# A change to a kernel

A Trainium2 kernel in raw Bass. Each change is traced through the code before it is run; then its result is given, and at the end why.

## The inputs

From the reference program:

~~~python
D_MODEL = 1024
BATCH = 1
SEQ = 256
DEPTH = 2
D_MIX = D_MODEL
CONV_CH = D_MIX // 2
SGU_CH = D_MIX - CONV_CH
CONV_GROUPS = 8
SGU_HEADS = 4
SGU_HEAD_DIM = SGU_CH // SGU_HEADS
CONV_WIDTH = 31
CHUNK = 128
D_IN = 2 * CONV_CH + 2 * SGU_CH
D_FF = 2816
N_EXPERTS = 8
TOP_K = 2
N_DENSE = (DEPTH + 1) // 2
N_MOE = DEPTH // 2
EPS = 1e-6
DEPTH_2 = 1
N_META = 16
BLOCK = 128
PAD = BLOCK - N_META
HEAD_DIM = 64
SB_HEADS = 8
SB_WIDTH = SB_HEADS * HEAD_DIM
SWA_Q_HEADS = 16
SWA_KV_HEADS = 2
SWA_GROUP = SWA_Q_HEADS // SWA_KV_HEADS
SWA_WIDTH = SWA_Q_HEADS * HEAD_DIM
SWA_KV_WIDTH = SWA_KV_HEADS * HEAD_DIM
WINDOW = 128
ROPE_THETA = 10000.0
RMS_EPS = 1e-6
SPLITS = (SB_WIDTH, SB_WIDTH, SB_WIDTH, SWA_WIDTH, SWA_KV_WIDTH, SWA_KV_WIDTH, SB_WIDTH, SWA_WIDTH, D_MODEL, D_MODEL)
IN_COLS = sum(SPLITS)
_drawn_inputs = setup_inputs
def setup_inputs(seed=0):
    out = dict(first_inputs(seed))
    for name, value in second_inputs(seed + 1).items():
        if name != "x":
            out[name + "_2"] = value
    return out
def setup_inputs(seed=0):
    import zlib
    import numpy as np
    out = dict(_drawn_inputs(seed))
    spreads = {}
    factors = {'conv_nb': 3.478,
     'sgu_nb': 3.863,
     'norm_gain_2': 7.977,
     'attn_sinks_2': 8.0,
     'final_norm_gain_2': 2.707}
    for name, (base, spread) in spreads.items():
        noise = np.random.default_rng([zlib.crc32(name.encode()), seed]).standard_normal(out[name].shape)
        drawn = base * np.exp(spread * noise) if base else spread * noise
        out[name] = __import__('jax').numpy.asarray(drawn.astype(out[name].dtype))
    for name, factor in factors.items():
        out[name] = (out[name] * factor).astype(out[name].dtype)
    return out
~~~

## The kernel

This version passes the check below. Parts that the changes do not touch are left out, as marked.

~~~python
import numpy as np
import concourse.bass as bass
from concourse import mybir
F32 = mybir.dt.float32
F32R = mybir.dt.float32r
BF16 = mybir.dt.bfloat16
I32 = mybir.dt.int32
ALU = mybir.AluOpType
ACT = mybir.ActivationFunctionType
AX = mybir.AxisListType
P = 128
T = 256
NB = T // P
D = 1024
KT = D // P
# ... lines 16 to 20 left out
FF = 2816
FT = FF // P
NE = 8
EPS = 1e-6
ITEMS = NE + (2 * T) // (P + 1)
NEG = -1e30
RAWS, SPLITS = 4, 3
RAWSB = 3
# ... lines 29 to 36 stand in the diff
BCH_IN, BCH_SB, BCH_SW, BCH_OUT = 20, 2, 4, 4
Q2W = 320
META = 16
HD = 64
# ... lines 41 to 44 left out
O_SBQ, O_SBK, O_SBV, O_SWQ = 0, 512, 1024, 1536
# ... lines 46 to 49 left out
def constants():
    i = np.arange(P)
    ident = np.eye(P)
    iota = np.tile(i[None, :], (P, 1))
    small = np.concatenate([ident, iota], 1)
# ... lines 55 to 63 left out
    mix = np.concatenate([causal, centre, mean8.reshape(P, -1), spread8.reshape(P, -1)], 1)
    before = (i[:, None] < i[None, :]).astype(float)
    e = np.arange(NE)
    earlier = np.tile((e[None, :] < e[:, None]).astype(float).reshape(1, -1), (P, 1))
    route = np.concatenate([before, np.ones((P, P)), earlier, np.tile(e[None, :], (P, 1))], 1)
# ... lines 69 to 74 left out
    half = HD // 2
    inv = np.float32(10000.0) ** (-np.arange(half, dtype=np.float32) / half)
    def angles(pos):
        a = pos.astype(np.float32)[:, None] * inv.astype(np.float32)[None, :]
        c, s = np.cos(a), np.sin(a)
        return np.concatenate([c, c], 1), np.concatenate([-s, s], 1)
    parts = [upto, -np.ones((P, P)), sbmask, np.concatenate([meta, own], 1), np.concatenate([prev, own], 1)]
# ... lines 82 to 89 stand in the diff
    def nbytes(shape, dt):
        return (int(np.prod(shape[1:])) * size[dt] + 31) // 32 * 32
    def place(name, shape, dt, cursor=None):
        cur = at if cursor is None else cursor
        t = nc.alloc_sbuf_tensor_at(name, list(shape), dt, offset=cur[0])
        cur[0] += nbytes(shape, dt)
        return t
    ring_at = at[0]
    raw = place("raw", [P, RAWS, SLOT], F32)
    high = place("high", [P, SPLITS, SLOT], F32R)
    low = place("low", [P, SPLITS, SLOT], F32R)
# ... lines 101 to 107 left out
    xT_hi = place("xT_hi", [P, KT, T], F32R)
    xT_lo = place("xT_lo", [P, KT, T], F32R)
    gain = place("gain", [P, D], F32)
    small = place("small", [P, 2 * P], F32)
    ident, iota = small[:, 0:P], small[:, P:2 * P]
    eps = place("eps", [P, 1], F32)
# ... lines 114 to 122 stand in the diff
    assert R0 + 56320 <= nc.sbuf_usable_end, (R0, nc.sbuf_usable_end)
    xn = nc.alloc_sbuf_tensor_at("xn", [P, NB, D], F32, offset=R0)
    cur = [R0 + 8192]
# ... lines 126 to 151 left out
    cur = [R0]
# ... lines 153 to 156 left out
    cur = [R0]
    eT_hi = place("eT_hi", [P, FT, P], F32R, cur)
    eT_lo = place("eT_lo", [P, FT, P], F32R, cur)
    eh = place("eh", [P, FF], F32, cur)
# ... lines 161 to 170 stand in the diff
    earlier = croute[:, 2 * P:2 * P + NE * NE].rearrange("p (a b) -> p a b", a=NE)
    number = croute[:, 2 * P + NE * NE:]
    router = place("router", [P, KT, NE], F32, cur)
    router_hi = place("router_hi", [P, KT, NE], F32R, cur)
    router_lo = place("router_lo", [P, KT, NE], F32R, cur)
    assert cur[0] <= nc.sbuf_usable_end
    cur = [R0 + 22528]
# ... lines 178 to 181 left out
    chosen = place("chosen", [P, NB, NE], F32, cur)
    top = place("top", [P, NB], F32, cur)
    share = place("share", [P, NB, NE], F32, cur)
    total = place("total", [P, NB], F32, cur)
    place_in = place("place_in", [P, NB, NE], F32, cur)
    crowd = place("crowd", [P, NE], F32, cur)
    crowds = place("crowds", [P, NE, NE], F32, cur)
# ... lines 189 to 195 stand in the diff
    mT_lo = place("mT_lo", [P, KT, P], F32R, spare)
    swqT_at = [spare[0] - 8192]
# ... lines 198 to 200 left out
    cur = [R0]
# ... lines 202 to 221 left out
    cur = [work]
# ... lines 223 to 237 left out
    cur = [gates_at]
# ... lines 239 to 243 left out
    ps = nc.alloc_psum_tensor("ps", [P, 8, 512], F32)
    TP = (4, 5)
    DOWN = (6, 7, 0, 1)
    def f(t):
        return t.bitcast(F32)
    def sem(name):
        return nc.alloc_semaphore(name)
    w_landed = [sem(f"w_landed{s}") for s in range(RAWS)]
    hi_made, lo_made, w_used = sem("hi_made"), sem("lo_made"), sem("w_used")
    wb_landed = [sem(f"wb_landed{s}") for s in range(RAWSB)]
# ... lines 254 to 260 stand in the diff
    sumsq_made = [sem(f"sumsq_made{b}") for b in range(NB)]
# ... lines 262 to 281 left out
    router_hi_made, router_lo_made = sem("router_hi_made"), sem("router_lo_made")
# ... lines 283 to 300 stand in the diff
    def mixer_source(l, j):
        if j < 8:
            q, kh = Z_ORDER[j // 2], j % 2
# ... lines 304 to 313 left out
    wg_v = a["moe_wg"].rearrange("l e (t p) n -> (l e) p t n", p=P)
    wu_v = a["moe_wu"].rearrange("l e (t p) n -> (l e) p t n", p=P)
# ... lines 316 to 325 stand in the diff
    def slot_view(ring, s, rows, width, kt=None):
        return ring[:, s, 0:rows * width].rearrange("p (t n) -> p t n", t=rows)
    def load(sp, c, src):
        if c >= RAWS:
            sp.wait_ge(lo_made, c - RAWS + 1)
        rows, width = src.shape[1], src.shape[2]
        sp.dma_start(slot_view(raw, c % RAWS, rows, width), src).then_inc(w_landed[c % RAWS], 16)
    def load_item(sp, i, j, src):
        sp.wait_ge(lo_made, chunk(i, j - RAWS + 1))
        rows, width = src.shape[1], src.shape[2]
# ... lines 336 to 360 left out
    def three(out, xh, xl, wh, wl, first, last):
        nc.tensor.matmul(out, xh, wh, start=first, stop=False)
        nc.tensor.matmul(out, xh, wl, start=False, stop=False)
        return nc.tensor.matmul(out, xl, wh, start=False, stop=last)
    def row_product(hT, lT, tiles, s, acc_of, blocks, first, last, rings=None, done=None):
        hr, lr = rings or (high, low)
        wh, wl = (slot_view(r, s, len(tiles), D) for r in (hr, lr))
# ... lines 368 to 380 left out
        for n, t in enumerate(tiles):
            for b in range(blocks):
# ... lines 383 to 393 stand in the diff
    xm_landed, meta_sum, meta_std, meta_made = sem("xm_landed"), sem("meta_sum"), sem("meta_std"), sem("meta_made")
# ... lines 395 to 414 left out
    META_TILES = {1: (192, 320, 0), 2: (0, 320, 128), 3: (0, 320, 448), 4: (0, 256, 768), 8: (0, 256, 1024)}
    META_ORDER = sorted(META_TILES)
    SBO, SWO = O_SBQ, O_SWQ
# ... lines 418 to 433 left out
    def second_loads(sp, n_items):
# ... lines 435 to 438 left out
        for c in range(BCH_IN + BCH_SB + BCH_SW + BCH_OUT):
# ... lines 440 to 448 left out
            sp.dma_start(slot_view(rawb, c % RAWSB, src.shape[1], src.shape[2]), src).then_inc(wb_landed[c % RAWSB], 16)
        for b in range(NB):
            sp.wait_ge(xn_made, 2 * NORMS - 1 + b)
# ... lines 452 to 460 stand in the diff
        pool.wait_ge(second_landed, 32)
        pool.tensor_copy(sbm[:, :], csec[:, 2 * P:3 * P]).then_inc(masks_made, 1)
        pool.tensor_copy(swm[:, :, :], csec[:, 3 * P:7 * P].rearrange("p (b n) -> p b n", b=NB)).then_inc(masks_made, 1)
        pool.tensor_copy(identb[:, :], ident).then_inc(masks_made, 1)
    def second_scalar(act, n_items, prepare, norm_std, xt_high):
        steps = [0]
        def step(ins):
            steps[0] += 1
            ins.then_inc(act_steps, 1)
            act.wait_ge(act_steps, steps[0])
        made = [0]
        def high_upto(c):
            while made[0] <= min(c, 29):
                c1 = made[0]
                act.wait_ge(wb_landed[c1 % RAWSB], 16 * (c1 // RAWSB + 1))
                if c1 >= SPLITS:
                    act.wait_ge(bw_used, c1 - SPLITS + 1)
                n = words_b(c1)
# ... lines 479 to 485 stand in the diff
        nc.scalar.activation(xm_junk[:, :], xm[:, :], ACT.Square, accum_out=meta_s[:, 0:1]).then_inc(meta_sum, 1)
        act.wait_ge(meta_sum, 1)
        nc.scalar.activation(meta_s[:, 1:2], meta_s[:, 0:1], ACT.Sqrt, bias=eps[0:META, 0:1], scale=1.0 / D).then_inc(meta_std, 1)
# ... lines 489 to 614 left out
    def second_vector(dve, n_items, step, norm_sum, norm_apply, xt_low):
        made = [0]
        def low_upto(c):
            while made[0] <= min(c, 29):
                c1 = made[0]
                dve.wait_ge(bhi_made, c1 + 1)
                n = words_b(c1)
# ... lines 622 to 628 stand in the diff
        dve.wait_ge(meta_std, 1)
        dve.wait_ge(gain_b_landed, 16)
        step(nc.vector.reciprocal(meta_s[:, 2:3], meta_s[:, 1:2]))
        nc.vector.scalar_tensor_tensor(xm[:, :], xm[:, :], meta_s[:, 2:3], gain_b[0:META, :], ALU.mult, ALU.mult).then_inc(meta_made, 1)
# ... lines 633 to 642 left out
        for q in range(9):
            low_upto(q + 2)
            if q in META_TILES:
                lo, hi, to = META_TILES[q]
# ... lines 647 to 651 left out
        half = HD // 2
# ... lines 653 to 1021 left out
    with nc.Block() as block:
        @block.sync
        def _(sp):
            for b in range(NB):
                sp.dma_start(x[:, b, :], a["x"][0, b * P:b * P + P, :]).then_inc(x_landed[b], 16)
            sp.dma_start(gain[:, :], a["norm_mix"][0:1, :].to_broadcast([P, D])).then_inc(gain_landed[0], 16)
            sp.dma_start(small[:, :], a["c_small"]).then_inc(small_landed, 16)
            c = 0
            for l in range(2):
                for j in range(MIX_CHUNKS):
                    load(sp, c, mixer_source(l, j))
                    c += 1
                if l == 0:
# ... lines 1035 to 1045 stand in the diff
            with sp.Fori(NE, ITEMS) as i:
# ... lines 1047 to 1052 stand in the diff
        def _(pool):
            def load_gain(n, src):
                pool.wait_ge(xn_made, 2 * n)
                pool.dma_start(gain[:, :], src.to_broadcast([P, D])).then_inc(gain_landed[1], 16)
            def load_mix(l):
                rows = rows16[:, :]
                pool.dma_start(cmix[:, :], a["c_mix"]).then_inc(mix_landed, 16)
                pool.dma_start(rows[0:4, :], a["sgu_b"][l]).then_inc(mix_landed, 16)
                for n, name in enumerate(("conv_b", "conv_ng", "conv_nb")):
                    pool.dma_start(rows[4 + 4 * n:8 + 4 * n, :], a[name][l].rearrange("(t p) -> t p", p=P)).then_inc(mix_landed, 16)
# ... lines 1063 to 1091 left out
            pool.wait_ge(mix_landed, 16 * 18)
            diagonals(1)
# ... lines 1094 to 1099 stand in the diff
        def _(act):
            made = [0]
# ... lines 1102 to 1217 left out
            for b in range(NB):
                nc.scalar.activation(xn_hi[:, b, :], xn[:, b, :], ACT.Copy).then_inc(xs_hi, 1)
# ... lines 1220 to 1276 stand in the diff
            made = [0]
# ... lines 1278 to 1282 left out
            def step(ins):
                steps[0] += 1
                ins.then_inc(dve_steps, 1)
                dve.wait_ge(dve_steps, steps[0])
# ... lines 1287 to 1323 left out
            def mixer(l):
# ... lines 1325 to 1341 left out
                def conv(first_tap, last_tap):
                    for k in range(first_tap, last_tap):
                        for n, t in enumerate(DVE_TILES, base + len(DVE_TILES) * k):
# ... lines 1345 to 1349 left out
                            else:
                                dve.wait_ge(conv_step, n - len(DVE_TILES) + 1)
                                ins = nc.vector.scalar_tensor_tensor(yT[:, t, :], src, w, yT[:, t, :], ALU.mult, ALU.add)
# ... lines 1353 to 1371 left out
                for b in range(NB):
                    dve.wait_ge(sp_filled, 2 * l + b + 1)
                    dve.wait_ge(u_made, 2 * l + b + 1)
                    for hh in range(SH):
                        part = u[:, b, hh * P:hh * P + P]
                        ins = nc.vector.scalar_tensor_tensor(part, ps[:, b, hh * P:hh * P + P], cols[:, hh:hh + 1], part,
# ... lines 1378 to 1393 left out
                for m in range(2):
                    dve.wait_ge(rb_filled, 2 * l + m + 1)
                    dve.wait_ge(yc_made, 2 * l + m + 1)
                    nc.vector.tensor_tensor(yT[:, 2 * m:2 * m + 2, :], yT[:, 2 * m:2 * m + 2, :],
                                            ps[:, 3 - m, :].rearrange("p (t n) -> p t n", t=2), ALU.mult).then_inc(yn_made, 1)
                for m in range(2):
                    dve.wait_ge(cat_hi, 4 * l + 3 + m)
                    nc.vector.tensor_tensor(xT_lo[:, 2 * m:2 * m + 2, :], sq[:, 2 * m:2 * m + 2, :],
# ... lines 1402 to 1407 stand in the diff
                dve.wait_ge(x_landed[b], 16)
                norm_apply(0, xn, b)
# ... lines 1410 to 1415 left out
            for j in range(FFN_CHUNKS):
                low_upto(c0 + min(j + 2, FFN_CHUNKS + 1))
                if j < 16 and j % 2 == 1:
                    q = j // 2
                    for b in range(NB):
                        dve.wait_ge(w_used, MIX_CHUNKS + 2 * q + 2)
                        dve.wait_ge(silu_made, 2 * q + b + 1)
                        part = h[:, b, (q % 4) * TW:(q % 4) * TW + TW]
# ... lines 1424 to 1450 left out
            nc.vector.tensor_scalar(chosen[:, :, :], rank[:, :, :], 1.5, None, ALU.is_lt).then_inc(chosen_made, 1)
# ... lines 1452 to 1456 left out
            step(nc.vector.tensor_tensor(share[:, :, :], share[:, :, :],
                                         total[:, :].rearrange("p (b o) -> p b o", o=1).to_broadcast([P, NB, NE]), ALU.mult))
            dve.wait_ge(places_ready, 1)
            step(nc.vector.scalar_tensor_tensor(place_in[:, :, :], ps[:, 1, 0:NB * NE].rearrange("p (b e) -> p b e", b=NB), 1.0,
# ... lines 1461 to 1554 stand in the diff
                item(i, low_item)
            dve.wait_ge(routed, 1)
            n_items = dve.value_load(plan[0:1, 3:4], min_val=NE - 1, max_val=ITEMS - 1) + 1
# ... lines 1558 to 1567 stand in the diff
            def norm_transposes(n, tn, b):
# ... lines 1569 to 1728 left out
            nc.tensor.matmul(ps[:, 1, NE:2 * NE], before, chosen[:, 1, :], start=True, stop=False)
            nc.tensor.matmul(ps[:, 1, NE:2 * NE], ones, chosen[:, 0, :], start=False, stop=True)
            nc.tensor.matmul(ps[:, 1, 2 * NE:3 * NE], ones, chosen[:, 0, :], start=True, stop=False)
# ... lines 1732 to 1804 stand in the diff
            pe.wait_ge(routed, 1)
            n_items = pe.value_load(plan[0:1, 3:4], min_val=NE - 1, max_val=ITEMS - 1) + 1
# ... lines 1807 to 1815 stand in the diff
        "meta_tokens_2", "norm_gain_2", "w_in_2", "w_branch_sb_2", "w_branch_swa_2", "w_out_2", "attn_sinks_2",
# ... lines 1817 to 1831 left out
~~~

## The check

Each version is built for the chip and then run in the instruction-level simulator with its race detector on. The run must end, and the outputs must be finite and agree with the reference within bounds. A version can fail by a data race, a semaphore race, a deadlock, NaN or inf, wrong values, a read of memory that it has not written, or a refusal by the build. The simulator fills memory that was never written with NaN and refuses most reads of bytes that still belong to an earlier tile. The race detector takes semaphore waits and drains, with what follows from them, as order. Queue order serves between TensorE's matmuls and transposes, except in the row-tile case below; on another engine it does not order a compute instruction's write after an earlier compute instruction's read, whatever the distance. It also counts as data races, when nothing orders them, two engines on one PSUM bank and 32-partition quadrant, reads included; two matmuls from different row tiles of one tiling mode into one bank and quadrant; and two Pool instructions in which different Q7 cores both read or both write the same 16 partitions, the cores being counted from each operand's start partition. A wait on an engine's compute instruction covers its earlier compute instructions. Most reads of SBUF or PSUM bytes last written under another tensor's name are refused, padding included.

## Change 1, to the kernel above

~~~diff
--- before.py
+++ after.py
@@ -29,8 +29,10 @@
 SLOT = 3072
 MIX_CHUNKS = 12
 FFN_CHUNKS = 24
-GW = 704
 TW = 352
+HALF = FF // 2
+HT = FT // 2
+PIECES = ((0, 512), (512, 1024), (1024, HALF))
 LAYER_CHUNKS = MIX_CHUNKS + FFN_CHUNKS
 MOE0 = LAYER_CHUNKS + MIX_CHUNKS
 SLOTB = 2560
@@ -82,8 +84,9 @@
     for pos in (META + i, META + P + i, i):
         parts += angles(pos)
     second = np.concatenate(parts, 1)
+    zero = np.zeros((1, D))
     return {k: np.ascontiguousarray(v, dtype=np.float32) for k, v in
-            dict(c_small=small, c_mix=mix, c_route=route, c_second=second).items()}
+            dict(c_small=small, c_mix=mix, c_route=route, c_second=second, c_zero=zero).items()}
 def model_program(nc, a, out):
     at = [((nc.sbuf_base + 63) // 64) * 64]
     size = {F32: 4, F32R: 4, I32: 4, BF16: 2}
@@ -114,9 +117,9 @@
     sumsq = place("sumsq", [P, NB], F32)
     std = place("std", [P, NB], F32)
     rstd = place("rstd", [P, NB], F32)
-    items = place("items", [P, ITEMS + 1, 4], F32)
-    now = place("now", [P, 2], F32)
-    gates_now = place("gates_now", [P, 2], F32)
+    row_of = place("row_of", [P, 2, NB], F32)
+    row_idx = place("row_idx", [P, 2, NB], I32)
+    row_gate = place("row_gate", [P, 2, NB], F32)
     unused = place("unused", [P, 24], F32)
     plan = place("plan", [P, 4], I32)
     R0 = at[0]
@@ -161,10 +164,19 @@
     xn_hi = place("xn_hi", [P, NB, D], F32R, cur)
     xn_lo = place("xn_lo", [P, NB, D], F32R, cur)
     pick = place("pick", [P, NB, P], F32R, cur)
-    drop = place("drop", [P, NB, P], F32R, cur)
     assert cur[0] <= nc.sbuf_usable_end, cur
-    xe_hi, eo_hi = (xT_hi[:, 4 * n:4 * n + 4, :].rearrange("p a b -> p (a b)") for n in range(2))
-    xe_lo, eo_lo = (xT_lo[:, 4 * n:4 * n + 4, :].rearrange("p a b -> p (a b)") for n in range(2))
+    xe_hi = xT_hi[:, 0:4, :].rearrange("p a b -> p (a b)")
+    xe_lo = xT_lo[:, 0:4, :].rearrange("p a b -> p (a b)")
+    cur = [R0 + 33792]
+    second_at = [cur[0]]
+    xg = place("xg", [P, D], F32, cur)
+    eo = place("eo", [P, D], F32, cur)
+    y_first = place("y_first", [P, NB, D], F32, cur)
+    y_second = place("y_second", [P, NB, D], F32, second_at)
+    assert cur[0] <= nc.sbuf_usable_end, cur
+    xs = nc.dram_tensor("xs", ((ITEMS + 1) * P, D), F32, kind="Internal").ap()
+    ys = nc.dram_tensor("ys", (ITEMS * P, D), F32, kind="Internal").ap()
+    xs_v, ys_v = (t.rearrange("(i p) n -> i p n", p=P) for t in (xs, ys))
     cur = [nc.sbuf_usable_end // 32 * 32 - 2112]
     croute = place("croute", [P, 2 * P + NE * NE + NE], F32, cur)
     before, ones = croute[:, 0:P], croute[:, P:2 * P]
@@ -189,7 +201,11 @@
     crowd_at = place("crowd_at", [P, NE], F32, cur)
     which = place("which", [P, 3, NE], F32, cur)
     planf = place("planf", [P, 4], F32, cur)
-    dots = place("dots", [P, 3, 5, NE], F32, cur)
+    dots = place("dots", [P, 3, NE], F32, cur)
+    over = place("over", [P, NB, NE], F32, cur)
+    shift = place("shift", [P, NE], F32, cur)
+    dest = place("dest", [P, NB, NE], F32, cur)
+    same = place("same", [P, NB, NE], F32, cur)
     assert cur[0] <= R0 + 22528 + 11264, cur
     meta_kv = place("meta_kv", [P, 1280], F32, spare)
     mT_hi = place("mT_hi", [P, KT, P], F32R, spare)
@@ -254,7 +270,7 @@
     bhi_made, blo_made, bw_used = sem("bhi_made"), sem("blo_made"), sem("bw_used")
     x_landed = [sem(f"x_landed{b}") for b in range(NB)]
     gain_landed = [sem("gain0_landed"), sem("gain_landed")]
-    region_free = sem("region_free")
+    region_free, pool_steps = sem("region_free"), sem("pool_steps")
     small_landed, gain_b_landed = sem("small_landed"), sem("gain_b_landed")
     mix_landed, route_landed, second_landed = sem("mix_landed"), sem("route_landed"), sem("second_landed")
     eps_made = sem("eps_made")
@@ -283,18 +299,26 @@
     logits_ready, logit_made, expo_made = sem("logits_ready"), sem("logit_made"), sem("expo_made")
     chosen_made, places_ready, routed = sem("chosen_made"), sem("places_ready"), sem("routed")
     xs_hi, xs_lo = sem("xs_hi"), sem("xs_lo")
-    now_made, pick_made = sem("now_made"), sem("pick_made")
+    pick_made, rows_made = sem("pick_made"), sem("rows_made")
+    g0_filled, g0_hi, g0_freed = sem("g0_filled"), sem("g0_hi"), sem("g0_freed")
+    xs_zero, xs_landed, xg_landed = sem("xs_zero"), sem("xs_landed"), sem("xg_landed")
+    eo_made, eo_landed, y_landed, moe_added = sem("eo_made"), sem("eo_landed"), sem("y_landed"), sem("moe_added")
     tp_filled, tp_hi, tp_freed = sem("tp_filled"), sem("tp_hi"), sem("tp_freed")
     esilu_made, emult_made = sem("esilu_made"), sem("emult_made")
-    eo_hi_made, eo_lo_made = sem("eo_hi_made"), sem("eo_lo_made")
     Z_ORDER = (1, 0, 3, 2)
     DVE_TILES = (0, 1, 3)
     PE_TILE = 2
     OUT_ROWS = (4, 6, 0, 2)
     def down_tiles(d):
         return range(3 * d, min(3 * d + 3, FT))
+    def half_tiles(d):
+        first = HT * (d // 4) + 3 * (d % 4)
+        return range(first, min(first + 3, HT * (d // 4 + 1)))
     def words(c):
-        j = (c - MOE0) % FFN_CHUNKS if c >= MOE0 else c % LAYER_CHUNKS - MIX_CHUNKS
+        if c >= MOE0:
+            j = (c - MOE0) % FFN_CHUNKS
+            return 2 * HALF if j < 16 else D * len(half_tiles(j - 16))
+        j = c % LAYER_CHUNKS - MIX_CHUNKS
         if j < 0:
             return 2048
         return 8 * TW if j < 16 else D * len(down_tiles(j - 16))
@@ -316,10 +340,11 @@
     wd_v = a["moe_wd"].rearrange("l e (t p) n -> (l e) p t n", p=P)
     def expert_source(e, j):
         if j < 16:
-            g, kh = j // 4, j % 2
-            w = wg_v if j % 4 < 2 else wu_v
-            return w[e, :, 4 * kh:4 * kh + 4, g * GW:g * GW + GW]
-        t = down_tiles(j - 16)
+            g, k = j // 4, 2 * (j % 4)
+            w = wg_v if g % 2 == 0 else wu_v
+            first = HALF * (g // 2)
+            return w[e, :, k:k + 2, first:first + HALF]
+        t = half_tiles(j - 16)
         return wd_v[e, :, t[0]:t[-1] + 1, :]
     def chunk(i, j):
         return MOE0 + FFN_CHUNKS * i + j
@@ -383,11 +408,12 @@
                 mm = products(n, t, b)
         return mm
     BATCHES = ((0, 4), (4, 8), (8, 11), (11, 15), (15, 19), (19, 22))
-    BATCH_GROUPS = (1, 2, 2, 3, 4, 4)
-    GATHER_AFTER = {19: (0, 1), 21: (2, 3)}
-    AFTER_T = {6: 0, 9: 1, 10: 2, 13: 3, 17: 4, 18: 5}
+    BATCH_BANKS = (6, 7, 6, 0, 1, 0)
+    FILLS = 8
+    X_AFTER = {20: (0, 1), 21: (1, 0)}
+    AFTER_T = {9: 0, 10: 1, 11: 2, 17: 3, 18: 4, 19: 5}
     def fill_no(i, pos):
-        return 16 * i + pos
+        return FILLS * i + pos
     def batch_of(tile):
         return next(n for n, (lo, hi) in enumerate(BATCHES) if lo <= tile < hi)
     NORMS = 7
@@ -452,9 +478,9 @@
             sp.dma_start(out[0, b * P:b * P + P, :], xn[:, b, :]).then_inc(out_written, 16)
         sp.wait_ge(out_written, 32)
     def second_small_loads(pool):
-        pool.wait_ge(region_free, 1)
         pool.memset(f(mT_hi[:, :, :]), 0.0).then_inc(mt_zero, 1)
         pool.memset(f(mT_lo[:, :, :]), 0.0).then_inc(mt_zero, 1)
+        pool.wait_ge(region_free, 1)
         pool.memset(sbkTm[:, :, :, :], 0.0).then_inc(mt_zero, 1)
         pool.dma_start(csec[:, :], a["c_second"]).then_inc(second_landed, 16)
         pool.dma_start(sinks[:, :], a["attn_sinks_2"][0:1, :].to_broadcast([P, SWH])).then_inc(second_landed, 16)
@@ -479,7 +505,7 @@
                 nc.scalar.activation(highb[:, c1 % SPLITS, 0:n], rawb[:, c1 % RAWSB, 0:n], ACT.Copy).then_inc(bhi_made, 1)
                 made[0] += 1
         prepare(ACT.Sqrt)
-        act.wait_ge(tp_freed, fill_no(n_items, 4))
+        act.wait_ge(moe_added, 3)
         norm_std(4, 0)
         norm_std(4, 1)
         act.wait_ge(xm_landed, 16)
@@ -622,7 +648,7 @@
                 nc.vector.tensor_tensor(lowb[:, c1 % SPLITS, 0:n], rawb[:, c1 % RAWSB, 0:n], f(highb[:, c1 % SPLITS, 0:n]),
                                         ALU.subtract).then_inc(blo_made, 1)
                 made[0] += 1
-        dve.wait_ge(tp_freed, fill_no(n_items, 4))
+        dve.wait_ge(moe_added, 4)
         norm_sum(4)
         norm_apply(4, x, 0)
         norm_apply(4, x, 1)
@@ -1035,11 +1061,26 @@
                     for j in range(FFN_CHUNKS):
                         load(sp, c, ffn_source(j))
                         c += 1
+                        if j in (7, 11, 15):
+                            k = 4 * (j // 4 - 1)
+                            rows = xs[k * P:(k + 4) * P, :]
+                            sp.dma_start(rows, a["c_zero"][0:1, :].to_broadcast([4 * P, D])).then_inc(xs_zero, 16)
+            def load_tokens(i):
+                if isinstance(i, int):
+                    sp.wait_ge(xs_landed, 16 * 2 * NB)
+                    sp.wait_ge(g0_filled, 4)
+                else:
+                    sp.wait_ge(tp_filled, fill_no(i, 0))
+                sp.dma_start(xg[:, :], xs_v[i + 1, :, :]).then_inc(xg_landed, 16)
             for j in range(FFN_CHUNKS):
+                if j == 12:
+                    load_tokens(0)
                 load(sp, c, expert_source(0, j))
                 c += 1
             with sp.Fori(1, NE) as i:
                 for j in range(FFN_CHUNKS):
+                    if j == 12:
+                        load_tokens(i)
                     load_item(sp, i, j, expert_source(i, j))
             sp.wait_ge(routed, 1)
             n_items = sp.value_load(plan[0:1, 3:4], min_val=NE - 1, max_val=ITEMS - 1) + 1
@@ -1047,6 +1088,8 @@
                 with sp.If(i < n_items):
                     e = sp.value_load(plan[0:1, bass.ds(i - NE, 1)], min_val=0, max_val=NE - 1)
                     for j in range(FFN_CHUNKS):
+                        if j == 12:
+                            load_tokens(i)
                         load_item(sp, i, j, expert_source(e, j))
             second_loads(sp, n_items)
         @block.gpsimd
@@ -1094,6 +1137,25 @@
             sgu_gain(1)
             load_gain(3, a["norm_ffn"][1:2, :])
             load_gain(4, a["norm_final"].rearrange("(o d) -> o d", o=1))
+            pool.wait_ge(rows_made, 1)
+            pool.wait_ge(xs_zero, 48)
+            for r in range(2):
+                for b in range(NB):
+                    pool.indirect_dma_start(xs, bass.IndirectOffsetOnAxis(row_idx[:, r, b:b + 1], 0), xn[:, b, :],
+                                            None).then_inc(xs_landed, 16)
+            pool.wait_ge(routed, 1)
+            n_items = pool.value_load(plan[0:1, 3:4], min_val=NE - 1, max_val=ITEMS - 1) + 1
+            for r, y in enumerate((y_first, y_second)):
+                pool.wait_ge(eo_landed, 16 * (n_items + r))
+                if r == 0:
+                    pool.wait_ge(g0_filled, 4)
+                else:
+                    pool.wait_ge(tp_filled, fill_no(n_items, 0))
+                pool.memset(unused[:, 22 + r:23 + r], 0.0).then_inc(pool_steps, 1)
+                pool.wait_ge(pool_steps, r + 1)
+                for b in range(NB):
+                    pool.indirect_dma_start(y[:, b, :], None, ys,
+                                            bass.IndirectOffsetOnAxis(row_idx[:, r, b:b + 1], 0)).then_inc(y_landed, 16)
             second_small_loads(pool)
             load_gain(5, a["final_norm_gain_2"].rearrange("(o d) -> o d", o=1))
         @block.scalar
@@ -1220,57 +1282,63 @@
             prepare(ACT.Exp)
             act.wait_ge(logit_made, 1)
             nc.scalar.activation(share[:, :, :], share[:, :, :], ACT.Exp).then_inc(expo_made, 1)
-            def gathered_high(fill, p):
-                act.wait_ge(tp_filled, fill + 1)
-                nc.scalar.activation(xe_hi[:, p * 2 * P:(p + 1) * 2 * P], ps[:, TP[p % 2], 0:2 * P], ACT.Copy).then_inc(tp_hi, 1)
-            def item(i, mh, finish):
+            def item(i, mh):
                 first = isinstance(i, int)
                 if not first:
                     mh(i, 0)
                     mh(i, 1)
-                if not first:
                     finish(i)
                 mh(i, 2)
                 for j in range(3, FFN_CHUNKS + 2):
                     if j < FFN_CHUNKS:
                         mh(i, j)
                     c = j - 2
-                    if c < 16 and c % 4 == 1:
-                        g = c // 4
+                    if c in (3, 11):
+                        half = c // 8
                         act.wait_ge(w_used, chunk(i, c) + 1)
-                        if first and g == 0:
+                        if first and half == 0:
                             act.wait_ge(routed, 1)
-                        for t in range(2):
-                            nc.scalar.activation(eh[:, g * GW + t * TW:g * GW + t * TW + TW], ps[:, t, 0:TW],
+                        for t, (lo, hi) in enumerate(PIECES):
+                            nc.scalar.activation(eh[:, half * HALF + lo:half * HALF + hi], ps[:, t, 0:hi - lo],
                                                  ACT.Silu).then_inc(esilu_made, 1)
                     if c in AFTER_T:
                         n = AFTER_T[c]
                         lo, hi = BATCHES[n]
-                        act.wait_ge(tp_filled, fill_no(i, 6 + n) + 1)
+                        act.wait_ge(tp_filled, fill_no(i, n) + 1)
+                        if first and n == 0:
+                            act.wait_ge(xs_landed, 16 * 2 * NB)
                         nc.scalar.activation(eT_hi[:, lo:hi, :].rearrange("p t n -> p (t n)"),
-                                             ps[:, TP[n % 2], 0:(hi - lo) * P], ACT.Copy).then_inc(tp_hi, 1)
-                    for p in GATHER_AFTER.get(c, ()):
-                        gathered_high(fill_no(i, 12 + p), p)
-            def finish(i):
+                                             ps[:, BATCH_BANKS[n], 0:(hi - lo) * P], ACT.Copy).then_inc(tp_hi, 1)
+                    if c in X_AFTER:
+                        part, bank = X_AFTER[c]
+                        act.wait_ge(tp_filled, fill_no(i, 6 + part) + 1)
+                        nc.scalar.activation(xe_hi[:, part * 4 * P:(part + 1) * 4 * P], ps[:, bank, :], ACT.Copy).then_inc(tp_hi, 1)
+            def finish(i, last=False):
                 act.wait_ge(w_used, chunk(i, 0))
+                act.wait_ge(eo_landed, 16 * i)
+                if last:
+                    act.wait_ge(y_landed, 16 * NB)
                 for half in range(2):
-                    nc.scalar.activation(eo_hi[:, half * 512:half * 512 + 512], ps[:, 6 + half, :], ACT.Copy).then_inc(eo_hi_made, 1)
+                    nc.scalar.activation(eo[:, half * 512:half * 512 + 512], ps[:, 6 + half, :], ACT.Copy).then_inc(eo_made, 1)
+                act.wait_ge(eo_made, 2 * i)
+                act.dma_start(ys_v[i - 1, :, :], eo[:, :]).then_inc(eo_landed, 16)
             def static_high(i, j):
                 if chunk(0, j) >= made[0]:
                     high_upto(chunk(0, j))
             def high_item(i, j):
                 make_high_item(act, i, j)
             for p in range(4):
-                gathered_high(p, p)
-            item(0, static_high, finish)
+                act.wait_ge(g0_filled, p + 1)
+                nc.scalar.activation(xe_hi[:, p * 2 * P:(p + 1) * 2 * P], ps[:, TP[p % 2], 0:2 * P], ACT.Copy).then_inc(g0_hi, 1)
+            item(0, static_high)
             with act.Fori(1, NE) as i:
-                item(i, high_item, finish)
+                item(i, high_item)
             act.wait_ge(routed, 1)
             n_items = act.value_load(plan[0:1, 3:4], min_val=NE - 1, max_val=ITEMS - 1) + 1
             with act.Fori(NE, ITEMS) as i:
                 with act.If(i < n_items):
-                    item(i, high_item, finish)
-            finish(n_items)
+                    item(i, high_item)
+            finish(n_items, last=True)
             second_scalar(act, n_items, prepare, norm_std, xt_high)
         @block.vector
         def _(dve):
@@ -1402,6 +1470,7 @@
                                             f(xT_hi[:, 2 * m:2 * m + 2, :]), ALU.subtract).then_inc(cat_lo, 1)
                 low_upto(c0 + MIX_CHUNKS)
             nc.vector.memset(eps[:, :], EPS).then_inc(eps_made, 1)
+            nc.vector.memset(row_of[:, :, :], 0.0).then_inc(eo_landed, 16)
             dve.wait_ge(x_landed[1], 16)
             norm_sum(0)
             for b in range(NB):
@@ -1461,94 +1530,75 @@
                                                 chosen[:, :, :], ALU.add, ALU.mult))
             step(nc.vector.tensor_scalar(place_in[:, :, :], place_in[:, :, :], -1.0, None, ALU.add))
             step(nc.vector.tensor_scalar(crowd[:, :], ps[:, 1, NB * NE:(NB + 1) * NE], P + 0.5, None, ALU.is_gt))
-            for b in range(NB):
-                step(nc.vector.tensor_copy(items[:, 0:NE, b], place_in[:, b, :]))
-                step(nc.vector.tensor_copy(items[:, 0:NE, 2 + b], share[:, b, :]))
-            def add_scattered(pos, half):
-                for b in range(NB):
-                    part = x[:, b, half * 512:half * 512 + 512]
-                    dve.wait_ge(tp_filled, pos + b + 1)
-                    nc.vector.scalar_tensor_tensor(part, ps[:, TP[b], :], gates_now[:, b:b + 1], part, ALU.mult,
-                                                   ALU.add).then_inc(tp_freed, 1)
-            def finish(i):
-                for half in range(2):
-                    dve.wait_ge(eo_hi_made, 2 * i + half - 1)
-                    nc.vector.tensor_tensor(eo_lo[:, half * 512:half * 512 + 512], ps[:, 6 + half, :],
-                                            f(eo_hi[:, half * 512:half * 512 + 512]), ALU.subtract).then_inc(eo_lo_made, 1)
-            def select(i):
-                row = items[:, i:i + 1, :] if isinstance(i, int) else items[:, bass.ds(i, 1), :]
-                nc.vector.tensor_copy(now[:, :], row[:, 0, 0:2]).then_inc(now_made, 1)
-                dve.wait_ge(now_made, 2 * i + 1)
-                for b in range(NB):
-                    nc.vector.tensor_scalar(pick[:, b, :], iota, now[:, b:b + 1], None, ALU.is_equal).then_inc(pick_made, 1)
-            def gathered_low(i, p):
-                dve.wait_ge(tp_hi, 10 * i + p + 1)
-                nc.vector.tensor_copy(xe_lo[:, p * 2 * P:(p + 1) * 2 * P], ps[:, TP[p % 2], 2 * P:4 * P]).then_inc(tp_freed, 1)
             def item(i, ml):
                 first = isinstance(i, int)
-                row = items[:, i:i + 1, :] if first else items[:, bass.ds(i, 1), :]
                 ml(i, 0)
                 ml(i, 1)
-                if not first:
-                    finish(i)
                 ml(i, 2)
                 for j in range(3, FFN_CHUNKS + 2):
                     if j < FFN_CHUNKS:
                         ml(i, j)
                     c = j - 2
-                    if c < 16 and c % 4 == 3:
-                        g = c // 4
+                    if c in (7, 15):
+                        half = c // 8
                         dve.wait_ge(w_used, chunk(i, c) + 1)
-                        for t in range(2):
-                            dve.wait_ge(esilu_made, 8 * i + 2 * g + t + 1)
-                            part = eh[:, g * GW + t * TW:g * GW + t * TW + TW]
-                            nc.vector.tensor_tensor(part, part, ps[:, 2 + t, 0:TW], ALU.mult).then_inc(emult_made, 1)
-                    if c == 3 and not first:
-                        add_scattered(fill_no(i, 0), 0)
-                    if c == 4 and not first:
-                        add_scattered(fill_no(i, 2), 1)
-                    if c == 4:
-                        if not first:
-                            dve.wait_ge(tp_freed, fill_no(i, 3) + 1)
-                        nc.vector.tensor_copy(gates_now[:, :], row[:, 0, 2:4]).then_inc(now_made, 1)
-                        dve.wait_ge(now_made, 2 * i + 2)
-                    if c == 5:
-                        for b in range(NB):
-                            dve.wait_ge(tp_filled, fill_no(i, 4 + b) + 1)
-                            nc.vector.tensor_copy(drop[:, b, :], ps[:, TP[b], 0:P]).then_inc(tp_freed, 1)
+                        for t, (lo, hi) in enumerate(PIECES):
+                            dve.wait_ge(esilu_made, 6 * i + 3 * half + t + 1)
+                            part = eh[:, half * HALF + lo:half * HALF + hi]
+                            nc.vector.tensor_tensor(part, part, ps[:, 3 + t, 0:hi - lo], ALU.mult).then_inc(emult_made, 1)
                     if c in AFTER_T:
                         n = AFTER_T[c]
                         lo, hi = BATCHES[n]
-                        dve.wait_ge(tp_hi, 10 * i + 4 + n + 1)
-                        nc.vector.tensor_tensor(eT_lo[:, lo:hi, :].rearrange("p t n -> p (t n)"), ps[:, TP[n % 2], 0:(hi - lo) * P],
+                        dve.wait_ge(tp_hi, fill_no(i, n) + 1)
+                        nc.vector.tensor_tensor(eT_lo[:, lo:hi, :].rearrange("p t n -> p (t n)"),
+                                                ps[:, BATCH_BANKS[n], 0:(hi - lo) * P],
                                                 f(eT_hi[:, lo:hi, :]).rearrange("p t n -> p (t n)"),
                                                 ALU.subtract).then_inc(tp_freed, 1)
-                    if c == 16:
-                        select(i + 1)
-                    for p in GATHER_AFTER.get(c, ()):
-                        gathered_low(i + 1, p)
+                    if c in X_AFTER:
+                        part, bank = X_AFTER[c]
+                        dve.wait_ge(tp_hi, fill_no(i, 6 + part) + 1)
+                        words = slice(part * 4 * P, (part + 1) * 4 * P)
+                        nc.vector.tensor_tensor(xe_lo[:, words], ps[:, bank, :], f(xe_hi[:, words]), ALU.subtract).then_inc(tp_freed, 1)
             def static_low(i, j):
                 if chunk(0, j) >= made[0]:
                     low_upto(chunk(0, j))
             def low_item(i, j):
                 make_low_item(dve, i, j)
-            select(0)
+            for b in range(NB):
+                nc.vector.tensor_scalar(pick[:, b, :], iota, place_in[:, b, 0:1], None, ALU.is_equal).then_inc(pick_made, 1)
             for p in range(4):
-                gathered_low(0, p)
+                dve.wait_ge(g0_hi, p + 1)
+                nc.vector.tensor_copy(xe_lo[:, p * 2 * P:(p + 1) * 2 * P], ps[:, TP[p % 2], 2 * P:4 * P]).then_inc(g0_freed, 1)
+            def experts(row):
+                return row.rearrange("p (o e) -> p o e", o=1).to_broadcast([P, NB, NE])
+            def tokens(column):
+                return column.rearrange("p (b o) -> p b o", o=1).to_broadcast([P, NB, NE])
             step(nc.vector.tensor_tensor(crowds[:, :, :], crowd[:, :].rearrange("p (o e) -> p o e", o=1).to_broadcast([P, NE, NE]),
                                          earlier, ALU.mult))
             step(nc.vector.tensor_reduce(crowd_at[:, :], crowds[:, :, :], AX.X, ALU.add))
+            step(nc.vector.tensor_tensor(shift[:, :], crowd_at[:, :], number, ALU.subtract))
+            step(nc.vector.tensor_scalar(shift[:, :], shift[:, :], float(P), float(P * (NE - 1)), ALU.mult, ALU.add))
+            step(nc.vector.tensor_scalar(over[:, :, :], place_in[:, :, :], P - 0.5, None, ALU.is_gt))
+            step(nc.vector.tensor_tensor(dest[:, :, :], over[:, :, :], experts(shift[:, :]), ALU.mult))
+            step(nc.vector.tensor_tensor(dest[:, :, :], dest[:, :, :], place_in[:, :, :], ALU.add))
+            step(nc.vector.tensor_scalar(shift[:, :], number, float(P), 1.0, ALU.mult, ALU.add))
+            step(nc.vector.tensor_tensor(dest[:, :, :], dest[:, :, :], experts(shift[:, :]), ALU.add))
+            step(nc.vector.tensor_tensor(dest[:, :, :], dest[:, :, :], chosen[:, :, :], ALU.mult))
+            step(nc.vector.tensor_reduce(row_of[:, 1, :], dest[:, :, :], AX.X, ALU.max))
+            step(nc.vector.tensor_reduce(row_of[:, 0, :], dest[:, :, :], AX.X, ALU.add))
+            step(nc.vector.tensor_tensor(row_of[:, 0, :], row_of[:, 0, :], row_of[:, 1, :], ALU.subtract))
+            for r in range(2):
+                step(nc.vector.tensor_tensor(same[:, :, :], dest[:, :, :], tokens(row_of[:, r, :]), ALU.is_equal))
+                step(nc.vector.tensor_tensor(same[:, :, :], same[:, :, :], share[:, :, :], ALU.mult))
+                step(nc.vector.tensor_reduce(row_gate[:, r, :], same[:, :, :], AX.X, ALU.add))
+            step(nc.vector.tensor_scalar(row_of[:, :, :], row_of[:, :, :], -1.0, None, ALU.add))
+            nc.vector.tensor_copy(row_idx[:, :, :], row_of[:, :, :]).then_inc(rows_made, 1)
             for k in range(ITEMS - NE):
                 step(nc.vector.scalar_tensor_tensor(which[:, k, :], crowd_at[:, :], float(k), crowd[:, :], ALU.is_equal, ALU.mult))
-                for n, row in enumerate((place_in[:, 0, :], place_in[:, 1, :], share[:, 0, :], share[:, 1, :])):
-                    step(nc.vector.tensor_tensor_reduce(out=dots[:, k, n, :], in0=which[:, k, :], in1=row, scale=1.0, scalar=0.0,
-                                                        op0=ALU.mult, op1=ALU.add, accum_out=items[:, NE + k, n:n + 1]))
-                step(nc.vector.tensor_tensor_reduce(out=dots[:, k, 4, :], in0=which[:, k, :], in1=number, scale=1.0, scalar=0.0,
+                step(nc.vector.tensor_tensor_reduce(out=dots[:, k, :], in0=which[:, k, :], in1=number, scale=1.0, scalar=0.0,
                                                     op0=ALU.mult, op1=ALU.add, accum_out=planf[:, k:k + 1]))
-            step(nc.vector.tensor_scalar(items[:, NE:ITEMS, 0:NB], items[:, NE:ITEMS, 0:NB], -float(P), None, ALU.add))
             step(nc.vector.tensor_reduce(planf[:, 3:4], crowd[:, :], AX.X, ALU.add))
             step(nc.vector.tensor_scalar(planf[:, 3:4], planf[:, 3:4], float(NE - 1), None, ALU.add))
-            step(nc.vector.memset(items[:, ITEMS, :], -1.0))
             nc.vector.tensor_copy(plan[:, :], planf[:, :]).then_inc(routed, 1)
             item(0, static_low)
             with dve.Fori(1, NE) as i:
@@ -1558,10 +1608,13 @@
             with dve.Fori(NE, ITEMS) as i:
                 with dve.If(i < n_items):
                     item(i, low_item)
-            finish(n_items)
+            for r, y in enumerate((y_first, y_second)):
+                for b in range(NB):
+                    dve.wait_ge(y_landed, 16 * (NB * r + b + 1))
+                    nc.vector.scalar_tensor_tensor(x[:, b, :], y[:, b, :], row_gate[:, r, b:b + 1], x[:, b, :], ALU.mult,
+                                                   ALU.add).then_inc(moe_added, 1)
+                dve.wait_ge(moe_added, NB * (r + 1))
             nc.vector.memset(one[:, :], 1.0).then_inc(region_free, 1)
-            add_scattered(fill_no(n_items, 0), 0)
-            add_scattered(fill_no(n_items, 2), 1)
             second_vector(dve, n_items, step, norm_sum, norm_apply, xt_low)
         @block.tensor
         def _(pe):
@@ -1732,73 +1785,72 @@
             nc.tensor.matmul(ps[:, 1, 2 * NE:3 * NE], ones, chosen[:, 1, :], start=False, stop=True).then_inc(places_ready, 1)
             keep_warm(3, 36)
             pe.wait_ge(xs_lo, 2)
-            def scatter(first_fill, half):
-                c = slice(half * 512, half * 512 + 512)
-                for b in range(NB):
-                    pe.wait_ge(tp_freed, first_fill + b - 1)
-                    nc.tensor.matmul(ps[:, TP[b], :], drop[:, b, :], eo_hi[:, c], start=True, stop=False)
-                    nc.tensor.matmul(ps[:, TP[b], :], drop[:, b, :], eo_lo[:, c], start=False, stop=True).then_inc(tp_filled, 1)
-            def gather(fill, p):
-                if not isinstance(fill, int) or fill >= 2:
-                    pe.wait_ge(tp_freed, fill - 1)
+            def gather(p):
+                if p >= 2:
+                    pe.wait_ge(g0_freed, p - 1)
                 for part, base in ((xn_hi, 0), (xn_lo, 2 * P)):
                     for kk in range(2):
                         k = 2 * p + kk
                         for b in range(NB):
                             mm = nc.tensor.matmul(ps[:, TP[p % 2], base + kk * P:base + kk * P + P],
                                                   part[:, b, k * P:k * P + P], pick[:, b, :], start=(b == 0), stop=(b == 1))
+                mm.then_inc(g0_filled, 1)
+            def token_tiles(i, part, bank):
+                pe.wait_ge(xg_landed, 16 * (i + 1))
+                pe.wait_ge(tp_freed, fill_no(i, 5 + part))
+                for kk in range(4):
+                    k = 4 * part + kk
+                    mm = nc.tensor.transpose(ps[:, bank, kk * P:kk * P + P], xg[:, k * P:k * P + P], ident)
                 mm.then_inc(tp_filled, 1)
             def item(i):
                 first = isinstance(i, int)
                 for j in range(16):
-                    g, up, kh = j // 4, j % 4 // 2, j % 2
+                    g, up, half = j // 4, j // 4 % 2, j // 8
                     pe.wait_ge(lo_made, chunk(i, j) + 1)
                     if j == 0:
-                        pe.wait_ge(tp_freed, 4 if first else fill_no(i, 0))
-                    if kh == 0 and not (first and g == 0):
-                        pe.wait_ge(emult_made if up else esilu_made, 8 * i + 2 * g)
-                    wh, wl = (slot_view(r, j % SPLITS, 4, GW) for r in (high, low))
-                    for k in range(4):
-                        kt = 4 * kh + k
-                        for t in range(2):
-                            c = slice(t * TW, t * TW + TW)
-                            mm = three(ps[:, 2 * up + t, 0:TW], xe_hi[:, kt * P:kt * P + P], xe_lo[:, kt * P:kt * P + P],
-                                       wh[:, k, c], wl[:, k, c], kt == 0, kt == KT - 1)
+                        if first:
+                            pe.wait_ge(g0_freed, 4)
+                        else:
+                            pe.wait_ge(tp_freed, fill_no(i, 0))
+                    if j == 4 and not first:
+                        pe.wait_ge(emult_made, 6 * i)
+                    if j == 8:
+                        pe.wait_ge(esilu_made, 6 * i + 3)
+                    if j == 12:
+                        pe.wait_ge(emult_made, 6 * i + 3)
+                    wh, wl = (slot_view(r, j % SPLITS, 2, HALF) for r in (high, low))
+                    for k in range(2):
+                        kt = 2 * (j % 4) + k
+                        for t, (lo, hi) in enumerate(PIECES):
+                            mm = three(ps[:, 3 * up + t, 0:hi - lo], xe_hi[:, kt * P:kt * P + P], xe_lo[:, kt * P:kt * P + P],
+                                       wh[:, k, lo:hi], wl[:, k, lo:hi], kt == 0, kt == KT - 1)
                     mm.then_inc(w_used, 1)
-                    if j == 3 and not first:
-                        pe.wait_ge(eo_lo_made, 2 * i)
-                        scatter(fill_no(i, 0), 0)
-                    if j == 4 and not first:
-                        scatter(fill_no(i, 2), 1)
-                    if j == 5:
-                        for b in range(NB):
-                            pe.wait_ge(tp_freed, fill_no(i, 4 + b) - 1)
-                            nc.tensor.transpose(ps[:, TP[b], 0:P], f(pick[:, b, :]), ident).then_inc(tp_filled, 1)
                     hidden_transposes(i, j)
                 for d in range(8):
                     j = 16 + d
-                    tiles = down_tiles(d)
+                    tiles = half_tiles(d)
                     pe.wait_ge(lo_made, chunk(i, j) + 1)
-                    pe.wait_ge(tp_freed, fill_no(i, 6 + batch_of(tiles[-1])) + 1)
+                    pe.wait_ge(tp_freed, fill_no(i, max(batch_of(tiles[-1]), 2)) + 1)
                     row_product(eT_hi, eT_lo, tiles, j % SPLITS, lambda b, half: 6 + half, 1, d == 0,
                                 d == 7).then_inc(w_used, 1)
                     hidden_transposes(i, j)
-                    if j in GATHER_AFTER:
-                        pe.wait_ge(pick_made, 2 * i + 4)
-                        for p in GATHER_AFTER[j]:
-                            gather(fill_no(i, 12 + p), p)
+                    if j in X_AFTER:
+                        token_tiles(i, *X_AFTER[j])
             def hidden_transposes(i, j):
                 if j in AFTER_T:
                     n = AFTER_T[j]
                     lo, hi = BATCHES[n]
-                    pe.wait_ge(emult_made, 8 * i + 2 * BATCH_GROUPS[n])
-                    pe.wait_ge(tp_freed, fill_no(i, 6 + n) - 1)
+                    pe.wait_ge(emult_made, 6 * i + n + 1)
+                    if n < 2 and not isinstance(i, int):
+                        pe.wait_ge(eo_made, 2 * i)
+                    if n in (2, 5):
+                        pe.wait_ge(tp_freed, fill_no(i, n) - 1)
                     for t in range(lo, hi):
-                        mm = nc.tensor.transpose(ps[:, TP[n % 2], (t - lo) * P:(t - lo + 1) * P], eh[:, t * P:t * P + P], ident)
+                        mm = nc.tensor.transpose(ps[:, BATCH_BANKS[n], (t - lo) * P:(t - lo + 1) * P], eh[:, t * P:t * P + P], ident)
                     mm.then_inc(tp_filled, 1)
             pe.wait_ge(pick_made, 2)
             for p in range(4):
-                gather(p, p)
+                gather(p)
             item(0)
             with pe.Fori(1, NE) as i:
                 item(i)
@@ -1807,9 +1859,6 @@
             with pe.Fori(NE, ITEMS) as i:
                 with pe.If(i < n_items):
                     item(i)
-            pe.wait_ge(eo_lo_made, 2 * n_items)
-            scatter(fill_no(n_items, 0), 0)
-            scatter(fill_no(n_items, 2), 1)
             second_tensor(pe, n_items, norm_transposes)
 _INS = ["x", "norm_mix", "w_in", "conv_w", "conv_b", "conv_ng", "conv_nb", "sgu_ng", "sgu_nb", "sgu_w", "sgu_b", "w_out",
         "norm_ffn", "ffn_wg", "ffn_wu", "ffn_wd", "moe_router", "moe_wg", "moe_wu", "moe_wd", "norm_final",
~~~

### Trace

1. Hunks in order.
- Constants: GW goes; HALF=1408, HT=11, PIECES of 512, 512 and 384 columns arrive.
- c_zero is a new [1,1024] constant.
- items, now, gates_now give way to row_of, row_idx, row_gate.
- drop and the eo hi/lo views go. xg, eo, y_first, y_second are placed from R0+33792, and DRAM xs and ys are added.
- dots shrinks; over, shift, dest, same are added.
- New semaphores: pool_steps, rows_made, g0_*, xs_*, xg_landed, eo_*, y_landed, moe_added.
- half_tiles, words, expert_source are recut.
- BATCH_BANKS is (6,7,6,0,1,0), FILLS is 8, X_AFTER is new.
- Two mT memsets move ahead of the region_free wait.
- Second-block ACT and DVE starts wait on moe_added.
- SP zero-fills xs and loads xg; Pool scatters xn and gathers y.
- ACT, DVE and PE items are rewritten around 3+3 banks. DVE computes row numbers and adds y to x.

2. Space. Permanent tensors lose 192+32+32 bytes and gain 3*32, so R0 does not rise. Scratch: dots goes from 480 to 96 bytes, and 64+32+64+64=224 are added, a decrease. The new overlay ends at R0+33792+4096+4096+8192=R0+50176, inside R0+56320. Chunks of 2*1408=2816 words and 3*1024=3072 words fit SLOT=3072.

3. Weight order. j=0..3 is gate half 0, 4..7 up half 0, 8..11 gate half 1, 12..15 up half 1, with k=2*(j%4) on both sides. half_tiles gives starts 0,3,6,9,11,14,17,20 with 3,3,3,2,3,3,3,2 tiles, 22 in all. The slot j%3 holds because 48 and 24 divide by 3.

4. Row numbers. For a chosen expert e, dest = place + 128e + 1. On overflow it adds 128*(crowd_at-e)+128*7, giving 128*(8+crowd_at)+(place-128)+1. That is the overflow item. Unchosen entries are zeroed by `chosen`. Max gives the larger row, and sum minus max the smaller. Each of these ops goes through step(), so each read-after-write is waited for. Subtracting 1 gives the 0-based row. The gate compares dest before that subtraction, so it matches. The values are small integers, exact in fp32.

5. DRAM coverage. ITEMS=8+512//129=11. xs has 12 blocks, and the fills at j=7,11,15 cover blocks 0-3, 4-7, 8-11. Item i loads block i+1, at most 11. Scatters wait `xs_zero, 48`, the full sum of three DMAs. The load waits `xs_landed, 64`, the full sum of four. The scattered rows are distinct. The Trainium skill does not say how a checker bounds an indirect destination, so nothing is concluded from that.

6. Does item 0 overwrite live data? eT_hi covers xn, which the scatters read; ACT waits `xs_landed, 16 * 2 * NB` before batch 0. eh covers the routing scratch; ACT waits `routed`, which follows every step. xg and eo cover xn_hi, read by the gathers; SP waits g0_filled 4, and ACT itself waited for 4. y_first covers xn_lo, and Pool waits g0_filled 4.

7. PSUM, item i. Batch 0 in bank 6 and batch 1 in bank 7 wait `eo_made, 2*i`, so ACT has read the old down sums. Batch 2 in bank 6 waits tp_freed 8i+1. Batch 3 in bank 0 waits emult 6i+4, which follows silu piece 0 of half 1. Batch 4 in bank 1 waits emult 6i+5. Batch 5 in bank 0 waits tp_freed 8i+4. The token tiles wait 8i+5 for bank 1 and 8i+6 for bank 0. Down d=0 waits 8i+3, freeing 6 and 7. The next item waits 8(i+1) before banks 0-2. Up half 1 waits emult 6i+3. No bank is reused early, on the first, a middle or the last trip.

8. Progress. DVE multiplies at c=7 and PE needs it at j=9. The last half is multiplied at c=15 and needed at j=17. Tiles 11-13 at d=4 follow batch 3 after j=17; tiles 17-19 at d=6 need batch 5 after j=19. High chunk c+2 needs its own load and w_used of c-1. No cycle appears here.

9. eo_landed. The row_of memset adds 16, so `act.wait_ge(eo_landed, 16 * i)` means that i-1 stores landed. A compute instruction adding 16 to a DMA semaphore goes against the Trainium skill's DMA page, which asks for a dedicated semaphore that is 0 at first DMA use. Numerically the value is unambiguous, since ACT waits for 16 before its first store. Whether the builder objects is not shown.

10. Last item. Pool round 0 waits 16*n, i.e. n-1 stores. A token's smaller row lies in a strictly earlier item, so those rows are present. ACT's last finish waits `y_landed, 16 * NB` = 32 before the last store, so that store cannot meet the round 0 reads of ys. Round 1 waits 16*(n+1). y_second covers xg and eo: tp_filled 8n closes xg, and the final store's landing closes eo.

11. y_landed by hand. Pool issues gather b=0 and then b=1, both `.then_inc(y_landed, 16)`, with nothing waited for between. DVE then executes `dve.wait_ge(y_landed, 16 * (NB * r + b + 1))`: 16, 32, 48, 64. Is 16 proof that b=0 landed? Both DMAs are in flight, and each engine posts its own +1. The DMA page ("Why a DMA increments its semaphore by 16 and not by 1") says later-DMA completions can fill an earlier DMA's count. Eight from each gather, or all 16 from b=1, satisfy 16. ACT's 32 is a full sum and sound; round 1 starts only after it. DVE's 32 and 64 are sound. DVE's 16 and 48 are not. The pool_steps wait stands before the pair, not inside it, so it does not help. Afterwards DVE reads y_first[:,0,:] with no other line ordering it.

12. Contrast: x_landed, w_landed and wb_landed have one semaphore per slot, and xs_landed and xs_zero are waited for only at their sum. xg_landed has one DMA in flight, since the next load waits tp_filled 8i.

13. The moved mT memsets run after Pool's `eo_landed, 16*(n+1)`. That follows ACT's w_used wait for all chunks, so the expert weight buffers are idle. The base of `spare` is left out, so this is not settled further. moe_added 3 covers the last add into x[:,0,:]; the body of norm_std is left out.

14. Weighing. Banks, overlays, row arithmetic and progress close on printed lines. The fault met is the wait for 16 (and again 48) on y_landed, which increments of either of two unordered gathers can meet. The forecast is a semaphore race reported there. The doubt is whether the checker treats one Pool queue's completions as ordered; the mixed use of eo_landed is a lesser risk.

Verdict before the run: it fails with a semaphore race (chance of passing: 36 in 100).

### Result

The version failed with a semaphore race.

~~~text
SemaphoreRace: DVE (I-3597) waits for semaphore $196 y_landed >= 16, which can be met by Pool (I-920) (incremented it to 16) and also by Pool (I-923) (incremented it to 32): on hardware the wait may pass after either.
~~~

## Trying a fix

Step 11 found it: I-3597 is DVE's first `y_landed` wait, for 16, and Pool's I-920 and I-923 are the round's two gathers. Round 1's wait for 48 has the same slip. Waiting for each round's whole sum, 32 and then 64, leaves neither gather uncounted.

~~~diff
--- before.py
+++ after.py
@@ -1610,6 +1610,6 @@
                     item(i, low_item)
             for r, y in enumerate((y_first, y_second)):
+                dve.wait_ge(y_landed, 16 * NB * (r + 1))
                 for b in range(NB):
-                    dve.wait_ge(y_landed, 16 * (NB * r + b + 1))
                     nc.vector.scalar_tensor_tensor(x[:, b, :], y[:, b, :], row_gate[:, r, b:b + 1], x[:, b, :], ALU.mult,
                                                    ALU.add).then_inc(moe_added, 1)
~~~

The waits become 32 and 64. Round 1's increments follow the 32 already counted: ACT waits for 32, its last store raises `eo_landed`, and only then does Pool issue round 1. No cycle arises, since ACT and Pool do not need DVE's first add for that. No space or count changes. What remains is a second fault, in round 1, the moved memsets or the second block, that this race hid. Chance of passing: 82 in 100.

The patched version passed the check.

The patch cures the fault: the waits at 32 and 64 each count both gathers of their round, and round 1's increments come only after the 32 that the first wait counts. It gives up the overlap of a round's first add with its second gather. A semaphore for each block, in the declaration, Pool's `.then_inc(y_landed, 16)` and the ACT and DVE waits, would keep it.

## Why change 1 failed

The deciding rule is on the Trainium skill's DMA page: two DMAs in flight on one semaphore can fill each other's count, so a partial count names neither. Before the change the adds into `x` read PSUM after `dve.wait_ge(tp_filled, pos + b + 1)`, counted by TensorE matmuls, which complete in order. On a chip, `y[:, 0, :]` might be read before all its bytes landed and then be added into `x`.

The trace in hindsight. Step 11 decided it: it put numbers to the four DVE waits, separated 16 and 48 from the full sums 32 and 64, and saw that `pool_steps` stands before the pair.

The result settles step 14's doubt: the check does not take completions of two gathers on one Pool queue as ordered. The patched version keeps the memset that adds 16 to `eo_landed` and passes, so the build and the check accept the line that step 9 doubted; that says nothing of a chip. Step 8's sentence on high chunks rested on the `high_upto` that `static_high` calls and on `make_high_item`, whose bodies are left out. Step 13 left the base of `spare` and the body of `norm_std` open; the patched version leaves those lines alone, and the check finds no fault there.

To carry over. When several DMAs increment one semaphore, ask of every wait which increments it does not count: each of them must be ordered after the wait or after the increments that the wait counts. A partial count that several DMAs in flight can fill together names none of them, even on one queue.
